# Network forward pass: convolution/state-space mixer, expert layer, feed-forward, two attentions

A Trainium2 kernel in Tile, and a series of changes to it. Each change is traced through the code, then its result is given.

Weights come from `wall` in chunks of eight 128 by 128 tiles, which `_load` brings in on the sync queue and `_split` turns into F32R high and low parts; `wtile` hands the tiles out strictly in the order of `self.pos`. `mm3` forms each product from three matmuls per tile, and `linear`, `pair` and `linear_cut` collect it in PSUM banks, tagged `mm` by default, before an evacuation function runs; in `linear` and `pair`, `flush` issues the work queued on `self.later` whose wait is 0 just before that evacuation. In `mixer` the 31-tap convolution puts two taps on the TensorEngine in `cacc` banks and spreads the others over ScalarE, GpSimd and VectorE, while the state-space generator `ssd` is stepped between projections. `gate` then scales and normalises `ys` and writes the split result to `yH` and `yL` for the output projection. Tile derives semaphores and slot reuse from the order in which the code writes and reads each tile.

## The inputs

The reference program's inputs, by name, type and shape:

~~~text
x: float32 [1, 256, 1024]
meta_tokens: float32 [16, 1024]
norm_mix_w: float32 [1, 1024]
w_in: float32 [1, 1024, 5136]
ssd_conv_w: float32 [1, 4, 2048]
ssd_conv_b: float32 [1, 2048]
ssd_dt_bias: float32 [1, 16]
ssd_A_log: float32 [1, 16]
ssd_D: float32 [1, 16]
ssd_norm_w: float32 [1, 1024]
conf_conv_w: float32 [1, 31, 1024]
conf_conv_b: float32 [1, 1024]
conf_ln_g: float32 [1, 1024]
conf_ln_b: float32 [1, 1024]
w_out: float32 [1, 2048, 1024]
norm_ffn_w: float32 [1, 1024]
peer_w_query: float32 [1, 1024, 2048]
peer_sub_keys_1: float32 [1, 8, 128, 128]
peer_sub_keys_2: float32 [1, 8, 128, 128]
peer_w_down: float32 [1, 16384, 1024]
peer_w_up: float32 [1, 16384, 1024]
norm_final_w: float32 [1024]
meta_tokens_2: float32 [16, 1024]
rel_bias_2: float32 [32, 16]
ln_ffn1_2: float32 [2, 1024]
ffn1_wi_2: float32 [2, 1024, 5632]
ffn1_wo_2: float32 [2, 2816, 1024]
ln_mix_2: float32 [2, 1024]
w_out_2: float32 [2, 1024, 1024]
ln_ffn2_2: float32 [2, 1024]
ffn2_wi_2: float32 [2, 1024, 5632]
ffn2_wo_2: float32 [2, 2816, 1024]
a_w_in_2: float32 [1, 1024, 3072]
a_qk_norm_2: float32 [1, 2, 64]
a_lambda_2: float32 [1, 4, 64]
a_subln_2: float32 [1, 128]
b_w_in_2: float32 [1, 1024, 584]
b_latent_norm_2: float32 [1, 2, 256]
b_w_uq_2: float32 [1, 256, 4608]
b_q_norm_2: float32 [1, 256]
b_w_uv_2: float32 [1, 16, 256, 64]
c_w_in_2: float32 [0, 1024, 1280]
c_qk_norm_2: float32 [0, 2, 64]
c_sinks_2: float32 [0, 16]
~~~

## The kernel

This version passes the check below. Parts that the changes do not touch are left out, as marked.

~~~python
from contextlib import ExitStack, contextmanager
import numpy as np
import concourse.bass as bass
import concourse.tile as tile
from concourse import mybir
F32 = mybir.dt.float32
F32R = mybir.dt.float32r
I32 = mybir.dt.int32
U32 = mybir.dt.uint32
AF = mybir.ActivationFunctionType
ALU = mybir.AluOpType
AX = mybir.AxisListType
PSUM = bass.MemoryType.PSUM
DRAM = bass.MemoryType.DRAM
P = 128
D = 1024
KD = D // P
S = 256
M = 16
T = M + S
DFF = 2816
KF = DFF // P
NEG = -1e30
GONE = -3e38
TPC = 8
HALF = 4
RB = 3
HB = 5
CUT = 3
LAST = 4
N1 = 4
NPOOL = 7
CONV_LATER = 1200
SHARE_A = 0.7
R0 = 271
PITCH = 320
AT = 64
NPAD = 64
OPAD = 80
QPAD = 112
EPAD = 80
GPADS = (368, 496, 368, 496)
RW = 400
VEC = {}
NVEC = 0
def _vec(name, n):
    global NVEC
    VEC[name] = (NVEC, n)
    NVEC += n
# ... lines 50 to 56 left out
def _tiles(w):
    k, m = w.shape
    return w.reshape(k // P, P, m // P, P).transpose(2, 0, 1, 3).reshape(-1, P, P)
def _tiles_cut(w, at):
    t = _tiles(w)
    kt = w.shape[0] // P
    a = t[: CUT * kt].reshape(CUT, kt, P, P)
    return np.concatenate([a[:, :at].reshape(-1, P, P), a[:, at:].reshape(-1, P, P), t[CUT * kt :]], 0)
def _cols(v):
    return np.ascontiguousarray(v.reshape(-1, P).T)
def weight_tiles(a):
    w_in = a["w_in"][0]
    z, xbc, dt, ca, cg = (w_in[:, 0:1024], w_in[:, 1024:3072], w_in[:, 3072:3088], w_in[:, 3088:4112], w_in[:, 4112:])
    out = []
    def pairs(x, y):
        n = x.shape[1] // P
        tx, ty = _tiles(x), _tiles(y)
        return np.stack([tx.reshape(n, -1, P, P), ty.reshape(n, -1, P, P)], 1).reshape(-1, P, P)
    cp = pairs(ca, cg)
    out.append(cp[: 16 * N1])
    out.append(_tiles(xbc))
    pad = np.zeros((D, P), np.float32)
    pad[:, :16] = dt
# ... lines 80 to 90 left out
    for l in range(2):
# ... lines 92 to 113 left out
        out.append(_tiles(a["ffn2_wo_2"][l]))
    n = sum(len(o) for o in out)
    if n % TPC:
        out.append(np.zeros((-n % TPC, P, P), np.float32))
    al = np.concatenate(out, 0)
    return np.ascontiguousarray(al.reshape(-1, TPC, P, P).transpose(0, 2, 1, 3)).reshape(-1, P, TPC * P)
def vectors(a):
    v = np.zeros((P, NVEC), np.float32)
    def put(name, x):
        o, n = VEC[name]
        v[: x.shape[0], o : o + n] = x
# ... lines 125 to 141 left out
    put("qk0", np.tile(a["a_qk_norm_2"][0, 0], 2)[:, None])
    put("qk1", np.tile(a["a_qk_norm_2"][0, 1], 2)[:, None])
# ... lines 144 to 162 left out
def buckets():
    rel = np.arange(RW) - R0
    n = np.abs(rel)
    large = np.full(RW, 8)
    for lo in (12, 16, 23, 32, 46, 64, 91):
        large += n >= lo
    b = np.where(rel > 0, 16, 0) + np.where(n < 8, n, large)
    return (np.arange(32)[:, None] == b[None, :]).astype(np.float32)
# ... lines 171 to 181 left out
class Net:
    def __init__(self, tc, ctx, I, out, dump=None):
        self.tc, self.nc, self.I, self.out = tc, tc.nc, I, out
        self.dump = dump or (lambda name, ap: None)
        nc = self.nc
        self.per = ctx.enter_context(tc.tile_pool(name="per", bufs=1))
        self.wp = ctx.enter_context(tc.tile_pool(name="wp", bufs=1))
        self.tp = ctx.enter_context(tc.tile_pool(name="tp", bufs=1))
        self.dr = ctx.enter_context(tc.tile_pool(name="dr", bufs=1, space=DRAM))
        per = self.per
        self.vecs = per.tile([P, NVEC], F32, name="vecs")
        nc.sync.dma_start(out=self.vecs[:, :KD], in_=I["vecs"][:, :KD])
        self.cst = per.tile([P, 7 * P], F32, name="cst")
# ... lines 195 to 202 left out
        self.ones = per.tile([P, P], F32, name="ones")
        nc.vector.memset(self.ones, 1.0)
        self.eps = {}
        for e in (1e-5, 1e-6):
            t = per.tile([P, 1], F32, name="eps%d" % len(self.eps))
            nc.vector.memset(t, e)
            self.eps[e] = t
        warm = per.tile([P, 1], F32, name="warm")
        nc.scalar.activation(out=warm, in_=self.eps[1e-5], func=AF.Sqrt)
        self.h = per.tile([P, KD, T], F32, name="h")
        per.tile([P, 48], F32, name="upad")
        u = [per.tile([P, KD * PITCH], F32R, name=n) for n in ("uH", "uL")]
        per.tile([P, 80], F32, name="wpad")
# ... lines 216 to 223 left out
        self.turn = 0.0
        self.share = 0.0
        self.factor = None
        self.over = ExitStack()
        self.later = []
    def behind(self, eng):
        return self.tc.issue_after(next(i for i in reversed(self.nc.cur_bb.bb.instructions) if i.engine == eng.engine))
    def vec(self, name, i=0, n=1):
        o, _ = VEC[name]
        return self.vecs[:, o + i : o + i + n]
    def bank(self, tag="mm"):
        return self.ps.tile([P, 512], F32, name=tag, tag=tag, bufs=self.banks[tag])
    @contextmanager
    def psum(self, mm, ax, acc):
        with self.tc.tile_pool(name="ps", bufs=1, space=PSUM) as self.ps:
            self.banks = {"mm": mm, "ax": ax, "acc": acc}
            yield
    def t_(self, tag, bufs=2, n=T, dt=F32):
        return self.tp.tile([P, n], dt, name=tag, tag=tag, bufs=bufs)
    def _load(self, c):
        t = self.wp.tile([P, TPC, P], F32, name="raw", tag="raw", bufs=RB)
        self.nc.sync.dma_start(out=t.rearrange("p t m -> p (t m)"), in_=self.I["wall"][c])
        self.raw[c] = t
    def load_to(self, n):
        while self.loaded < min(n, self.nchunk):
            self._load(self.loaded)
            self.loaded += 1
    def _split(self, g):
        nc = self.nc
        w = self.raw[g // 2][:, (g % 2) * HALF : (g % 2) * HALF + HALF]
        H = self.wp.tile([P, HALF, P], F32R, name="wH", tag="wH", bufs=HB)
        L = self.wp.tile([P, HALF, P], F32R, name="wL", tag="wL", bufs=HB)
        nc.scalar.activation(out=H, in_=w, func=AF.Copy)
        self.turn += self.share
        eng = nc.vector
        if self.turn >= 1.0:
# ... lines 260 to 265 left out
    def wtile(self):
        g, i = divmod(self.pos, HALF)
        self.pos += 1
        self.load_to(g // 2 + RB)
        while self.split < min(g + HB - 1, 2 * self.nchunk) and self.split // 2 < self.loaded:
            self._split(self.split)
            self.split += 1
        self.hl.pop(g - 1, None)
        H, L = self.hl[g]
        return H[:, i], L[:, i]
    def mm3(self, ps, x, kt, a=0, b=None):
        mm = self.nc.tensor.matmul
        for k in range(a, kt if b is None else b):
            H, L = self.wtile()
            xH, xL = x(k)
            mm(ps, H, xH, start=(k == 0), stop=False)
            mm(ps, H, xL, start=False, stop=False)
            mm(ps, L, xH, start=False, stop=(k == kt - 1))
    def flush(self, all=False):
        todo, self.later = self.later, []
        for wait, f in todo:
            if wait and not all:
                self.later.append((wait - 1, f))
            else:
                f()
    def linear(self, mt, kt, x, n, evac, tags=("mm",)):
        for m in range(mt):
            ps = self.bank(tags[m % len(tags)])[:, :n]
            self.mm3(ps, x, kt)
            self.flush()
            evac(m, ps)
    def linear_cut(self, mt, kt, at, x, n, evac):
        ps = [self.bank()[:, :n] for _ in range(CUT)]
        for m in range(CUT):
            self.mm3(ps[m], x, kt, 0, at)
        for m in range(CUT):
            self.mm3(ps[m], x, kt, at, kt)
            evac(m, ps[m])
        self.linear(mt - CUT, kt, x, n, lambda m, p: evac(m + CUT, p))
    def pair(self, mt, kt, x, n, evac, second="mm"):
        for m in range(mt):
            a = self.bank()[:, :n]
            self.mm3(a, x, kt)
            b = self.bank(second)[:, :n]
            self.mm3(b, x, kt)
            self.flush()
            evac(m, a, b)
    def hilo(self, H, L, src, scale=1.0):
        nc = self.nc
        nc.scalar.activation(out=H, in_=src, func=AF.Copy, scale=scale)
        if isinstance(scale, float) and scale == 1.0:
            nc.vector.tensor_tensor(out=L, in0=src, in1=H.bitcast(F32), op=ALU.subtract)
        else:
            nc.vector.scalar_tensor_tensor(out=L, in0=src, scalar=scale, in1=H.bitcast(F32), op0=ALU.mult, op1=ALU.subtract)
    def root(self, out, src, scale, eps):
        self.nc.scalar.activation(out=out, in_=src, func=AF.Sqrt, scale=scale, bias=self.eps[eps][: src.shape[0]])
        self.nc.vector.reciprocal(out=out, in_=out)
    def head_sum(self, out, sel, sq, start, stop, wait=0):
        nc = self.nc
        n = sq.shape[-1]
        H, L = (self.bp.tile([P, n], F32R, name=t, bufs=2) for t in ("sqH", "sqL"))
        nc.scalar.activation(out=H, in_=sq, func=AF.Copy)
        nc.gpsimd.tensor_tensor(out=L, in0=sq, in1=H.bitcast(F32), op=ALU.subtract)
        def products():
            nc.tensor.matmul(out, sel, H, start=start, stop=False)
            nc.tensor.matmul(out, sel, L, start=False, stop=stop)
        self.later.append((wait, products))
    def u(self, a=0, b=T):
        if a == M and b == T:
            return lambda k: (self.vH[:, k], self.vL[:, k])
        return lambda k: (self.uH[:, k, a:b], self.uL[:, k, a:b])
    def norm_begin(self, wname, a=0, b=T):
        self.nw, self.na, self.nb = wname, a, b
        self.ssq = self.t_("ssq", 2)
    def norm_tile(self, d):
# ... lines 341 to 343 left out
        if d == 0:
            nc.scalar.activation(out=self.ssq[:, a:b], in_=src, func=AF.Square)
        else:
            sq = self.t_("sq", 3)
            nc.scalar.activation(out=sq[:, a:b], in_=src, func=AF.Square)
            nc.gpsimd.tensor_tensor(out=self.ssq[:, a:b], in0=self.ssq[:, a:b], in1=sq[:, a:b], op=ALU.add)
    def norm_end(self, eps, r=None):
        a, b = self.na, self.nb
        ps = self.bank("ax")[:, : b - a]
        self.nc.tensor.matmul(ps, self.ones, self.ssq[:, a:b], start=True, stop=True)
        if r is None:
            r = self.t_("rstd", 2)
        self.root(r[:, a:b], ps, 1.0 / D, eps)
        return r
    def bias_scratch(self, pool):
        nc = self.nc
        row = self.dr.tile([16, RW], F32, name="brow")
        self.bdram = self.dr.tile([P, 16 * RW], F32, name="bdram")
        hot = pool.tile([P, RW + 16], F32, name="hot", tag="xa", bufs=2)
        nc.scalar.dma_start(out=hot[:32], in_=self.I["hot"])
        yield
        ps = self.bank("ax")
        nc.tensor.matmul(ps[:16, :RW], hot[:32, RW:], hot[:32, :RW], start=True, stop=True)
        vb = pool.tile([16, RW], F32, name="vb")
        nc.scalar.activation(out=vb, in_=ps[:16, :RW], func=AF.Copy)
        nc.scalar.dma_start(out=row, in_=vb)
        nc.scalar.dma_start(out=self.bdram, in_=bass.AP(tensor=row.tensor, offset=row.offset, ap=[[0, P], [1, 16 * RW]]))
    def bias_load(self, pool):
        nc = self.nc
        def view(n, q0, k, hs=slice(0, 16)):
            off = R0 - q0 + hs.start * RW
            return bass.AP(tensor=self.bdram.tensor, offset=self.bdram.offset + off, ap=[[16 * RW - 1, n], [RW, hs.stop - hs.start], [1, k]])
        self.b1 = pool.tile([P, 16, 144], F32, name="b1")
        self.b2 = pool.tile([P, 16, T], F32, name="b2")
        self.b0 = pool.tile([M, 16, M], F32, name="b0")
        def piece(m):
            if m >= 8:
                return
            hs = slice(2 * m, 2 * m + 2)
            with self.behind(nc.sync):
                if m == 0:
                    nc.sync.dma_start(out=self.b0, in_=view(M, 0, M))
# ... lines 386 to 390 left out
    def mixer(self):
        nc = self.nc
        h = self.h
        with ExitStack() as ctx:
            self.share = 0.2
            self.norm_begin("norm_mix")
            for d in range(KD):
                self.norm_tile(d)
            pool = ctx.enter_context(self.tc.tile_pool(name="mx", bufs=1))
            cin = pool.tile([P, KD, 14 + T], F32, name="cin")
            nc.gpsimd.memset(cin[:, :, :14], 0.0)
            cy = pool.tile([P, KD, S], F32, name="cy")
            yH, yL = self.vH, self.vL
            xs = pool.tile([P, 16, T], F32, name="xs")
            sz = pool.tile([P, KD, S], F32, name="sz")
            NU = 2
            pool.tile([P, NPAD], F32, name="npad")
            nH = pool.tile([P, KD, PITCH], F32R, name="nH")[:, :, :T]
            nL = pool.tile([P, KD, PITCH], F32R, name="nL")[:, :, :T]
            un = lambda a=0, b=T: lambda k: (nH[:, k, a:b], nL[:, k, a:b])
            r = None
            def scaled():
                nonlocal r
                r = self.norm_end(1e-5)
                for d in range(KD):
                    t = self.t_("t", 2)
                    nc.vector.scalar_tensor_tensor(out=t, in0=h[:, d], scalar=self.vec("norm_mix", d), in1=r, op0=ALU.mult, op1=ALU.mult)
                    nc.scalar.activation(out=nH[:, d], in_=t, func=AF.Copy)
                    (nc.gpsimd if d % 2 else nc.vector).tensor_tensor(out=nL[:, d], in0=t, in1=nH[:, d].bitcast(F32), op=ALU.subtract)
            def conf0(m, a, b):
                if m == 0:
                    scaled()
                g = self.t_("g", 2)
                nc.vector.tensor_tensor(out=g, in0=b, in1=r, op=ALU.mult)
                nc.scalar.activation(out=g, in_=g, func=AF.Sigmoid)
                nc.vector.tensor_tensor(out=cin[:, m, 14:], in0=a, in1=r, op=ALU.mult)
                nc.gpsimd.tensor_tensor(out=cin[:, m, 14:], in0=cin[:, m, 14:], in1=g, op=ALU.mult)
            def conf(m, a, b):
                g = self.t_("g", 2)
                nc.scalar.activation(out=g, in_=b, func=AF.Sigmoid)
                nc.vector.tensor_tensor(out=cin[:, m, 14:], in0=a, in1=g, op=ALU.mult)
            NPE = 2
            cacc = {}
            def conv_pe(m):
                if m % 2 == 0:
                    cacc[m // 2] = self.bank("acc")
                ps = cacc[m // 2][:, m % 2 * S : m % 2 * S + S]
                for k in range(NPE):
                    dg = pool.tile([P, P], F32, name="dg", bufs=4)
                    nc.scalar.activation(out=dg, in_=self.ident, func=AF.Copy, scale=self.vec("cw_c", m * 31 + k))
                    nc.tensor.matmul(ps, dg, cin[:, m, k : k + S], start=(k == 0), stop=(k == NPE - 1))
            cp = {}
            def conv(ms):
                for k in range(NPE, 31):
                    for m in ms:
                        w = self.vec("cw_c", m * 31 + k)
                        src = cin[:, m, k : k + S]
                        acc = cacc[m // 2][:, m % 2 * S : m % 2 * S + S]
                        if k == NPE:
                            cp[m] = pool.tile([P, S], F32, name="cp", bufs=4)
                            nc.scalar.activation(out=cp[m], in_=src, func=AF.Identity, scale=w, bias=self.vec("cb_c", m))
                        elif k < NPE + NPOOL:
                            t2 = pool.tile([P, S], F32, name="t2", bufs=4)
                            nc.scalar.activation(out=t2, in_=src, func=AF.Copy, scale=w)
                            nc.gpsimd.tensor_tensor(out=cp[m], in0=cp[m], in1=t2, op=ALU.add)
                        else:
                            nc.vector.scalar_tensor_tensor(out=acc, in0=src, scalar=w, in1=acc, op0=ALU.mult, op1=ALU.add)
                for m in ms:
                    nc.vector.tensor_tensor(out=cy[:, m], in0=cacc[m // 2][:, m % 2 * S : m % 2 * S + S], in1=cp[m], op=ALU.add)
            def xbc(m, ps):
                acc = pool.tile([P, RW + 16], F32, name="xa", bufs=2)[:, :T]
                nc.scalar.activation(out=acc, in_=ps, func=AF.Identity, scale=self.vec("cw_x", 4 * m + 3), bias=self.vec("cb_x", m))
                for k in range(3):
                    n = 3 - k
                    nc.vector.scalar_tensor_tensor(out=acc[:, n:], in0=ps[:, : T - n], scalar=self.vec("cw_x", 4 * m + k), in1=acc[:, n:], op0=ALU.mult, op1=ALU.add)
                nc.scalar.activation(out=xs[:, m], in_=acc, func=AF.Silu)
            self.pair(NU, KD, self.u(), T, conf0)
            def conf1(m):
                self.pair(1, KD, un(), T, lambda _, a, b: conf(m, a, b))
                conv_pe(m)
            for m in range(NU):
                conv_pe(m)
            for m in range(NU, N1):
                conf1(m)
            with self.tc.high_priority(-CONV_LATER):
                for m in range(0, N1, 2):
                    conv((m, m + 1))
            self.share = SHARE_A
            self.linear(16, KD, un(), T, xbc)
            bs = self.bias_scratch(pool)
            next(bs)
            dt = pool.tile([16, T], F32, name="dt")
            dta = pool.tile([16, T], F32, name="dta")
            def dtf(m, ps):
                ab = pool.tile([16, T], F32, name="dab")
                nc.vector.tensor_scalar(out=dt, in0=ps[:16], scalar1=self.vec("dtb")[:16], scalar2=None, op0=ALU.add)
                nc.vector.scalar_tensor_tensor(out=ab, in0=dt, scalar=-1.0, in1=dt, op0=ALU.mult, op1=ALU.max)
                nc.scalar.activation(out=ab, in_=ab, func=AF.Exp, scale=-1.0)
                nc.scalar.activation(out=ab, in_=ab, func=AF.Ln, bias=1.0)
                nc.vector.scalar_tensor_tensor(out=dt, in0=dt, scalar=0.0, in1=ab, op0=ALU.max, op1=ALU.add)
                an = pool.tile([P, RW + 16], F32, name="an", tag="xa", bufs=2)[:16, :1]
                nc.scalar.activation(out=an, in_=self.vec("alog")[:16], func=AF.Exp)
                nc.vector.tensor_scalar(out=dta, in0=dt, scalar1=an, scalar2=-1.0, op0=ALU.mult, op1=ALU.mult)
            self.linear(1, KD, un(), T, dtf)
            def zf(m, ps):
                nc.scalar.activation(out=sz[:, m], in_=ps, func=AF.Copy)
            def z2(c):
                self.linear(2, KD, un(M, T), S, lambda m, ps: zf(m + 2 * c, ps))
            ys = pool.tile([P, KD, S], F32, name="ys")
            def gate(q):
                ds = range(4 * q, 4 * q + 4)
                for d in ds:
                    nc.vector.scalar_tensor_tensor(out=ys[:, d], in0=xs[:, d, M:], scalar=self.vec("ssd_D", d), in1=ys[:, d], op0=ALU.mult, op1=ALU.add)
                    nc.scalar.activation(out=sz[:, d], in_=sz[:, d], func=AF.Silu)
                    nc.gpsimd.tensor_tensor(out=ys[:, d], in0=ys[:, d], in1=sz[:, d], op=ALU.mult)
                ps = self.bank("ax")[:2, :S]
                for d in ds:
                    sq = self.t_("sq", 3)[:, :S]
                    nc.scalar.activation(out=sq, in_=ys[:, d], func=AF.Square)
                    i = d // 2 - 2 * q
                    nc.tensor.matmul(ps, self.band1[:, 15 - i : 17 - i], sq, start=(d == ds[0]), stop=(d == ds[-1]))
                rg = pool.tile([P, S], F32, name="rg", bufs=1)
                nc.gpsimd.memset(rg, 0.0)
                self.root(rg[:2], ps, 1.0 / 256, 1e-5)
                ps = self.bank("ax")
                for i in range(2):
                    nc.tensor.matmul(ps[:, i * S : i * S + S], self.ident[:, i : i + 1].to_broadcast([P, P]), rg, start=True, stop=True)
                for d in ds:
                    i = d // 2 - 2 * q
                    nc.vector.scalar_tensor_tensor(out=ys[:, d], in0=ys[:, d], scalar=self.vec("ssd_nw", d), in1=ps[:, i * S : i * S + S], op0=ALU.mult, op1=ALU.mult)
                    self.hilo(yH[:, d], yL[:, d], ys[:, d])
            with self.tc.tile_pool(name="sd", bufs=1) as sp:
                sd = self.ssd(sp, xs, dt, dta, ys)
                rest = [(conf1, m) for m in range(N1, 8)] + [(z2, c) for c in range(4)]
                for c, n in enumerate((2, 2, 1, 1, 0, 1, 1)):
                    next(sd, None)
                    if c == 3:
                        next(bs, None)
                    if c == 5:
                        gate(0)
                    for f, m in [rest.pop(0) for _ in range(n)]:
                        f(m)
                        if f is conf1 and m % 2:
                            with self.tc.high_priority(-CONV_LATER):
                                conv((m - 1, m))
                for _ in sd:
                    pass
                gate(1)
            pool = ctx.enter_context(self.tc.tile_pool(name="my", bufs=1))
            pool.tile([P, 64], F32, name="cpad")
            cH = pool.tile([P, KD, S], F32R, name="cH")
            cL = pool.tile([P, KD, S], F32R, name="cL")
            def layer_norm():
                mean = pool.tile([P, S], F32, name="mean")
                ps = self.bank("ax")[:, :S]
                for d in range(KD):
                    nc.tensor.matmul(ps, self.ones, cy[:, d], start=(d == 0), stop=(d == KD - 1))
                nc.scalar.activation(out=mean, in_=ps, func=AF.Copy, scale=1.0 / D)
                ps = self.bank("ax")[:, :S]
                for d in range(KD):
                    nc.vector.tensor_tensor(out=cy[:, d], in0=cy[:, d], in1=mean, op=ALU.subtract)
                    sq = self.t_("sq", 3)[:, :S]
                    nc.scalar.activation(out=sq, in_=cy[:, d], func=AF.Square)
                    nc.tensor.matmul(ps, self.ones, sq, start=(d == 0), stop=(d == KD - 1))
                rs = pool.tile([P, S], F32, name="rs")
                self.root(rs, ps, 1.0 / D, 1e-5)
                for d in range(KD):
# ... lines 558 to 560 left out
                    self.hilo(cH[:, d], cL[:, d], cy[:, d])
            self.dump("ys", ys)
            layer_norm()
            def add(m, ps):
                nc.vector.tensor_tensor(out=h[:, m, M:], in0=ps, in1=h[:, m, M:], op=ALU.add)
            self.linear_cut(8, KD, 4, lambda k: (yH[:, k], yL[:, k]), S, add)
            self.norm_begin("norm_ffn", M, T)
            def add2(m, ps):
                add(m, ps)
                self.norm_tile(m)
            self.linear(8, KD, lambda k: (cH[:, k], cL[:, k]), S, add2)
            self.dump("hA", h)
    def ssd(self, pool, xs, dt, dta, ys):
        nc = self.nc
        prev = pool.tile([P, 16, 64], F32, name="prev")
        span = ((0, M), (M, P), (M + P, P))
        V = {}
        def prep(c):
# ... lines 579 to 583 left out
            tk = pool.tile([P, 2, 16], F32, name="tk", bufs=3)
# ... lines 585 to 589 left out
            acs = pool.tile([P, 16], F32, name="acs", bufs=3)
            nc.vector.tensor_copy(out=acs[:L], in_=ps[:L, :16])
            wst = None
            if c < 2:
                wst = pool.tile([P, 16], F32, name="wst", bufs=2)
# ... lines 595 to 597 left out
            if c < 2:
# ... lines 599 to 601 left out
                bt = pool.tile([P, 4, P], F32, name="bt", bufs=2)
                nc.scalar.activation(out=bt[:L].rearrange("p g n -> p (g n)"), in_=ps[:L], func=AF.Copy)
            if c:
# ... lines 605 to 607 left out
                cb = pool.tile([P, 4, P], F32, name="cb", bufs=2)
                nc.vector.tensor_tensor(out=cb, in0=ps.rearrange("p (g l) -> p g l", l=P), in1=self.tri[:, None, :].to_broadcast([P, 4, P]), op=ALU.mult)
            V[c] = tk, acs, wst, bt, cb
        def front(c, q):
# ... lines 612 to 620 left out
            if c:
                xdt = pool.tile([P, 8, 64], F32, name="xdt", bufs=2)
                nc.vector.tensor_tensor(out=xdt, in0=v, in1=tk[:, 1, hs, None].to_broadcast([P, 8, 64]), op=ALU.mult)
            if c < 2:
                xst = pool.tile([P, 8, 64], F32, name="xst", bufs=2)
                nc.vector.tensor_tensor(out=xst[:L], in0=v, in1=wst[:L, hs, None].to_broadcast([L, 8, 64]), op=ALU.mult)
            if c:
                A = pool.tile([P, 8, P], F32, name="A", bufs=2)
                Mt = pool.tile([P, 8, P], F32, name="Mt", bufs=2)
# ... lines 630 to 639 left out
                if c < 2:
                    cd = pool.tile([P, 8], F32, name="cd", bufs=2)
# ... lines 642 to 651 left out
        def outp(c, q):
# ... lines 653 to 655 left out
            for i in range(4):
                for e in range(2):
# ... lines 658 to 660 left out
                    nc.tensor.matmul(o, prev[:, 8 * q + hh], A[:, hh], start=False, stop=True)
            nc.scalar.activation(out=ys[:, 4 * q : 4 * q + 4, a - M : a - M + L], in_=ps.rearrange("p (i l) -> p i l", l=P), func=AF.Copy)
        def state(c, q):
            L = span[c][1]
# ... lines 665 to 677 left out
        for q in range(2):
            front(0, q)
            state(0, q)
        yield
        prep(1)
        prep(2)
        front(1, 0)
        yield
        front(1, 1)
        outp(1, 0)
        state(1, 0)
        yield
        front(2, 0)
        outp(1, 1)
        state(1, 1)
        yield
        front(2, 1)
        yield
        outp(2, 0)
        yield
        outp(2, 1)
    def peer(self):
        nc = self.nc
        h = self.h
        NT = P
        with ExitStack() as ctx:
            pool = ctx.enter_context(self.tc.tile_pool(name="pr", bufs=1))
            buf = pool.tile([P, NT, S], F32, name="buf")
            hd_ = self.dr.tile([P, KD, S], F32, name="hd")
            sel = [self.t_("g", 2)[:, :S] for _ in range(2)]
            gsel = self.t_("ssq", 2)[:, :S]
            rows = lambda a, b: buf[:, a:b].rearrange("p a b -> p (a b)")
            sc = rows(112, 128).rearrange("p (t m k) -> p t m k", t=2, k=P)
            keys = rows(104, 112).rearrange("p (h w k) -> p h w k", w=2, k=P)
# ... lines 712 to 715 left out
            def carve(*shape):
                nonlocal at
                n = int(np.prod(shape))
                v = small[:, at : at + n]
                at += n
                if len(shape) == 1:
                    return v
                names = "abcd"[: len(shape)]
                return v.rearrange("p (%s) -> p %s" % (" ".join(names), " ".join(names)), **{c: k for c, k in zip(names[1:], shape[1:])})
            self.over.enter_context(self.psum(3, 1, 4))
            r = None
            def qf(m, ps):
                nonlocal r
                if r is None:
                    r = self.norm_end(1e-5)[:, M:]
                q = buf[:, 100 + m % 4]
                nc.vector.tensor_tensor(out=q, in0=ps, in1=r, op=ALU.mult)
                def scores():
                    p2 = self.bank("ax")
                    for tt in range(2):
                        nc.tensor.matmul(p2[:, tt * P : (tt + 1) * P], q[:, tt * P : (tt + 1) * P], keys[:, m // 2, m % 2], start=True, stop=True)
                    nc.scalar.activation(out=sc[:, :, m], in_=p2[:, :S].rearrange("p (t k) -> p t k", k=P), func=AF.Copy)
                self.later.append((0, scores))
            self.linear(16, KD, self.u(M), S, qf)
            nc.scalar.dma_start(out=hd_, in_=h[:, :, M:])
            for d in range(KD):
# ... lines 742 to 754 left out
            def top16(val, idx, src):
                nc.vector.max(out=val[:, :8], in_=src)
                nc.vector.max_index(out=idx[:, :8], in_max=val[:, :8], in_values=src)
                nc.vector.match_replace(out=src, in_to_replace=val[:, :8], in_values=src, imm_value=GONE)
                nc.vector.max(out=val[:, 8:], in_=src)
                nc.vector.max_index(out=idx[:, 8:], in_max=val[:, 8:], in_values=src)
            def route(tt):
                iu, tpu = ii.bitcast(U32), tpo.bitcast(U32)
                for hd in range(8):
                    for w in range(2):
                        top16(v[:, hd, w], iu[:, hd, w], sc[:, tt, 2 * hd + w])
                        yield
                nc.vector.tensor_copy(out=fi, in_=iu)
                nc.vector.tensor_scalar(out=fi[:, :, 0], in0=fi[:, :, 0], scalar1=128.0, scalar2=None, op0=ALU.mult)
                for dst, src in ((cand, v), (cidx, fi)):
                    o = 0
                    for r0, r1, n in ((0, 1, 16), (1, 2, 8), (2, 4, 5), (4, 8, 3), (8, 16, 1)):
# ... lines 772 to 776 left out
                        o += k * n
                    yield
                for hd in range(8):
                    top16(tv[:, hd], tpu[:, hd], cand[:, hd])
                    if hd % 2:
                        yield
                nc.vector.tensor_copy(out=tpf, in_=tpu)
                for q in range(8):
                    qs = slice(q, q + 1)
                    nc.vector.tensor_tensor(out=hot[:, q], in0=tpf[:, q, :, None].to_broadcast([P, 16, 54]), in1=self.iota[:, None, :54].to_broadcast([P, 16, 54]), op=ALU.is_equal)
                    nc.vector.tensor_tensor(out=hot[:, q], in0=hot[:, q], in1=cidx[:, q, None, :].to_broadcast([P, 16, 54]), op=ALU.mult)
                    yield
                    nc.vector.tensor_reduce(out=tpf[:, q], in_=hot[:, q], axis=AX.X, op=ALU.add)
                    yield
                nc.vector.tensor_tensor(out=fi[:, :, 0], in0=tv, in1=tv[:, :, 0:1].to_broadcast([P, 8, 16]), op=ALU.subtract)
                nc.scalar.activation(out=fi[:, :, 0], in_=fi[:, :, 0], func=AF.Exp)
# ... lines 793 to 803 left out
                nc.vector.tensor_copy(out=e[:, 128:256].rearrange("p (h j) -> p h j", j=16), in_=i2)
                yield
                ts = slice(tt * P, (tt + 1) * P)
                p2 = self.bank("ax")
# ... lines 808 to 812 left out
                nc.vector.tensor_copy(out=gsel[:, ts], in_=p2[:, 256:384])
                yield
            flat = h.rearrange("p d t -> p (d t)")
            oh = [flat[:, 1024 * i : 1024 * (i + 1)].rearrange("p (t w k) -> p t w k", w=2, k=P) for i in range(2)]
# ... lines 817 to 839 left out
            def value(r, ps):
                n = 4 * done
                if n < S:
                    nc.scalar.activation(out=buf[:, r, n:], in_=ps[:, n:], func=AF.Gelu)
                if n:
                    t = self.t_("t", 2)
                    nc.scalar.activation(out=t[:, :n], in_=ps[:, :n], func=AF.Gelu)
                    (nc.gpsimd if r % 2 else nc.vector).tensor_tensor(out=buf[:, r, :n], in0=t[:, :n], in1=buf[:, r, :n], op=ALU.mult)
            self.share = 0.5
            for r_ in range(NT):
                self.linear(1, KD, self.u(M), S, lambda m, ps: value(r_, ps))
                pace += 1.5
                while pace >= 1:
                    pace -= 1
                    while work:
                        try:
                            next(work[0])
                            break
                        except StopIteration:
                            work.pop(0)
                if r_ >= 60:
                    assert not work
                    if pend >= 0 and done < S // 4:
                        gates(pend, r_ + 1)
                        done += 1
# ... lines 865 to 867 left out
            assert done == S // 4, done
            self.share = 0.0
            y = [self.bank("acc") for _ in range(4)]
            N0 = NT - LAST
            def act(r):
                i = r % LAST if r < N0 else LAST + r - N0
                t = self.uH[:, i, AT:], self.uL[:, i, AT:]
                self.hilo(*t, buf[:, r])
                acts[r] = t
            def add(r, d):
                H, L = self.wtile()
                o = y[d // 2][:, (d % 2) * S : (d % 2 + 1) * S]
                aH, aL = acts[r]
                for i, (a, b) in enumerate(((H, aH), (H, aL), (L, aH))):
                    nc.tensor.matmul(o, a, b, start=(r == 0 and d % 2 == 0 and i == 0), stop=(r == NT - 1 and i == 2), skip_group_check=True)
                return o
            acts = {}
            act(0)
            act(1)
            for r in range(N0):
                if r + 2 < N0:
                    act(r + 2)
                if N0 - 3 * LAST <= r < N0 and (N0 - r) % 3 == 0:
                    act(NT - (N0 - r) // 3)
                for d in range(KD):
                    add(r, d)
                if r == 4:
                    nc.scalar.dma_start(out=h[:, :, M:], in_=hd_)
                    nc.scalar.dma_start(out=h[:, :, :M], in_=self.I["mt2"])
                    w2 = pool.tile([P, KD], F32, name="w2")
# ... lines 898 to 903 left out
            def u(d):
                self.hilo(self.uH[:, d, M:T], self.uL[:, d, M:T], h[:, d, M:], w2[:, d : d + 1])
            for d in range(KD):
# ... lines 907 to 912 left out
                for t, scale in ((q[0], 1.0), (q[1], self.vec("norm_fin", d))):
                    sq = self.t_("sq", 3)[:, :S] if d else t
                    nc.scalar.activation(out=sq, in_=o, func=AF.Square, scale=scale)
                    if d:
                        nc.gpsimd.tensor_tensor(out=t, in0=t, in1=sq, op=ALU.add)
# ... lines 918 to 920 left out
            def factor():
# ... lines 922 to 930 left out
                nc.vector.tensor_tensor(out=rn[:, M:], in0=t, in1=r, op=ALU.mult)
                with self.tc.high_priority(-600):
                    for d in range(KD):
                        nc.vector.scalar_tensor_tensor(out=h[:, d, M:], in0=h[:, d, M:], scalar=self.vec("norm_fin", d), in1=r, op0=ALU.mult, op1=ALU.mult)
# ... lines 935 to 937 left out
    def ffn(self, nxt, final=False, lo=0, each=None, pad=GPADS[0]):
        nc = self.nc
        with self.tc.tile_pool(name="ff", bufs=1) as pool:
            n = T - lo
            w = 512 if n > S else S
            pool.tile([P, pad], F32, name="gpad")
            gH = pool.tile([P, KF, w], F32R, name="gH")[:, :, :n]
            gL = pool.tile([P, KF, w], F32R, name="gL")[:, :, :n]
            r = None
            def act(m, a, b):
                nonlocal r
                if r is None:
                    r = (self.factor or (lambda: self.norm_end(1e-6)))()[:, lo:]
                    self.factor = None
                s = self.t_("g", 2, n)
# ... lines 953 to 963 left out
            def add(m, ps):
                nc.vector.scalar_tensor_tensor(out=self.h[:, m, lo:], in0=ps, scalar=0.5, in1=self.h[:, m, lo:], op0=ALU.mult, op1=ALU.add)
                if nxt:
                    self.norm_tile(m)
                if final:
                    nc.sync.dma_start(out=self.out[:, m], in_=self.h[:, m, M:])
            self.linear(8, KF, lambda k: (gH[:, k], gL[:, k]), n, add)
    def proj_out(self, oH, oL, nxt, lo=0):
        self.norm_begin(nxt, lo)
        def add(m, ps):
            self.nc.vector.tensor_tensor(out=self.h[:, m, lo:], in0=ps, in1=self.h[:, m, lo:], op=ALU.add)
            self.norm_tile(m)
        self.linear_cut(8, KD, 6, lambda k: (oH[:, k], oL[:, k]), T - lo, add)
    QT = ((0, M, M), (M, P, 144), (144, P, T))
    PIECES = ((0, 72), (72, 72), (144, P))
    def pieces(self, n):
        return [p for p in self.PIECES if p[0] < n]
    def token_root(self, pool, ps, nh, scale, mul):
        nc = self.nc
        ss = pool.tile([16, T], F32, name="ss", bufs=1)
        nc.vector.tensor_copy(out=ss[:nh], in_=ps)
        p2 = self.bank("ax")
        for g, (a, n, _) in enumerate(self.QT):
            nc.tensor.transpose(p2[:n, g * nh : (g + 1) * nh], ss[:nh, a : a + n], self.ident[:nh, :nh])
        rq = pool.tile([P, 3, nh], F32, name="rq", bufs=2)
# ... lines 989 to 995 left out
    def attn_a(self, nxt):
        nc = self.nc
        with ExitStack() as ctx:
            pool = ctx.enter_context(self.tc.tile_pool(name="aa", bufs=1))
            lm = pool.tile([P, 4], F32, name="lm")
# ... lines 1001 to 1007 left out
            nlam = pool.tile([P, 1], F32, name="nlam")
            nc.vector.tensor_tensor(out=nlam, in0=lm[:, 3:4], in1=lm[:, 2:3], op=ALU.subtract)
            nc.vector.tensor_scalar(out=nlam, in0=nlam, scalar1=-(0.8 - 0.6), scalar2=None, op0=ALU.add)
            w01 = pool.tile([P, 2], F32, name="w01")
            nc.vector.tensor_scalar(out=w01, in0=self.halfm, scalar1=self.vec("qk0"), scalar2=self.vec("qk1"), op0=ALU.mult, op1=ALU.mult)
            wsub = pool.tile([P, 1], F32, name="wsub")
            nc.vector.tensor_scalar(out=wsub, in0=self.vec("subln"), scalar1=0.8, scalar2=None, op0=ALU.mult)
            kz = pool.tile([P, 8, 2, T], F32, name="kz")
            qq = pool.tile([P, 8, T], F32, name="qq")
            vt = pool.tile([P, 3, 8, P], F32, name="vt")
            r = None
            pk = self.bank("acc")[:16, :T]
            def kf(m, ps):
                nonlocal r
                if r is None:
                    r = self.norm_end(1e-6)
                nc.vector.tensor_tensor(out=kz[:, m, 0], in0=ps, in1=r, op=ALU.mult)
                sq = self.t_("sq", 3)
                nc.scalar.activation(out=sq, in_=kz[:, m, 0], func=AF.Square)
                self.head_sum(pk, self.bands[:, 1, 14 - 2 * m : 30 - 2 * m], sq, m == 0, m == 7, 0)
            self.linear(8, KD, self.u(), T, kf)
            rk = pool.tile([P, T], F32, name="rk")
            nc.gpsimd.memset(rk, 0.0)
            self.later.append((0, lambda: self.root(rk[:16], pk, 1.0 / 64, 1e-6)))
            def kscale(m):
                p2 = self.bank("ax")[:, :T]
                for i in range(2):
                    nc.tensor.matmul(p2[64 * i : 64 * i + 64], self.ident[:, 2 * m + i : 2 * m + i + 1].to_broadcast([P, 64]), rk, start=True, stop=True)
                for i in (1, 0):
                    nc.vector.scalar_tensor_tensor(out=kz[:, m, i], in0=kz[:, m, 0], scalar=w01[:, i : i + 1], in1=p2, op0=ALU.mult, op1=ALU.mult)
            pq = self.bank("acc")[:16, :T]
            def qf(m, ps):
                if m:
                    kscale(m - 1)
                nc.vector.tensor_tensor(out=qq[:, m], in0=ps, in1=r, op=ALU.mult)
                sq = self.t_("sq", 3)
                nc.scalar.activation(out=sq, in_=qq[:, m], func=AF.Square)
                self.head_sum(pq, self.bands[:, 1, 14 - 2 * m : 30 - 2 * m], sq, m == 0, m == 7, 0)
# ... lines 1046 to 1057 left out
            pool.tile([P, OPAD], F32, name="opad")
            oH = pool.tile([P, 8, PITCH], F32R, name="oH")[:, :, :T]
            oL = pool.tile([P, 8, PITCH], F32R, name="oL")[:, :, :T]
            def tail(items):
                on = [pool.tile([P, 4, P], F32, name="on", bufs=4) for _ in items]
                so = pool.tile([P, 3, 4], F32, name="so", bufs=2)
# ... lines 1064 to 1078 left out
            def meta(h0):
                po[0] = self.bank()
                for i in range(4):
                    nc.tensor.matmul(po[0][:M, i * P : (i + 1) * P], pt0[:, h0 + i], vt[:M, 0, h0 + i], start=True, stop=True)
            po = {}
            def logits(g, hd):
                a, n, nk = self.QT[g]
                bt = self.b1 if g == 1 else self.b2
                lg = pool.tile([P, 2, T], F32, name="lg", bufs=4)
# ... lines 1088 to 1092 left out
            def attend(g, hd, lg):
# ... lines 1094 to 1097 left out
                st = pool.tile([P, 2, 2], F32, name="st", bufs=4)
# ... lines 1099 to 1108 left out
                pt = pool.tile([P, 3, P], F32, name="pt", bufs=2)
# ... lines 1110 to 1133 left out
    def meta_p(self, pool, qq, kz, rq, nlam):
# ... lines 1135 to 1140 left out
        lg = pool.tile([M, 16, M], F32, name="lg0")
        st = pool.tile([M, 2, 16], F32, name="st0")
# ... lines 1143 to 1159 left out
        pt = pool.tile([M, 8, M], F32, name="pt0")
        nc.scalar.activation(out=pt.rearrange("p h k -> p (h k)"), in_=p2[:M, :128], func=AF.Copy)
        return pt
    def attn_b(self, nxt):
        nc = self.nc
        with ExitStack() as ctx:
            pool = ctx.enter_context(self.tc.tile_pool(name="ab", bufs=1))
            uv = pool.tile([P, 2048], F32, name="uv")
            nc.scalar.dma_start(out=uv, in_=self.I["uv"])
            ckv = pool.tile([P, 2, T], F32, name="ckv")
            cq = pool.tile([P, 2, T], F32, name="cq")
            pool.tile([P, QPAD], F32, name="qpad")
            qH = pool.tile([P, 2, PITCH], F32R, name="qH")[:, :, :T]
            qL = pool.tile([P, 2, PITCH], F32R, name="qL")[:, :, :T]
            kix = pool.tile([P, 2, T], F32, name="kix")
            wix = pool.tile([8, T], F32, name="wix")
            qi = pool.tile([P, 4, T], F32, name="qi")
            vt = pool.tile([P, 3, 1024], F32, name="vt")
            pool.tile([P, EPAD], F32, name="epad")
            oH = pool.tile([P, 8, S], F32R, name="oH")
            oL = pool.tile([P, 8, S], F32R, name="oL")
# ... lines 1181 to 1220 left out
            wt = pool.tile([P, 2, 8], F32, name="wt")
# ... lines 1222 to 1226 left out
            def qif(m, ps):
                nc.scalar.activation(out=qi[:, m], in_=ps, func=AF.Copy)
# ... lines 1229 to 1231 left out
            for g in (1, 2):
                a, n, nk = self.QT[g]
                sc = pool.tile([P, T], F32, name="sc", bufs=1)
# ... lines 1235 to 1244 left out
                wk = pool.tile([P, T], F32, name="wk", bufs=2)
                m8 = pool.tile([P, 8], F32, name="m8", bufs=2)
# ... lines 1247 to 1260 left out
            def query(hd):
                if hd % 8 == 0:
                    pqs[hd // 8] = self.bank("acc")[:8, :T]
                t = pool.tile([P, 2, T], F32, name="qa", bufs=10 + QS)
                qa[hd] = t
                sqs = []
                def qaf(m, ps):
                    nc.scalar.activation(out=t[:, m], in_=ps, func=AF.Copy, scale=self.vec("q_norm", m))
                    sq = self.t_("sq", 3)
                    nc.scalar.activation(out=sq, in_=ps, func=AF.Square)
                    sqs.append(sq)
# ... lines 1272 to 1275 left out
            QS = 2
# ... lines 1277 to 1284 left out
            def logits(g, hh, rq):
# ... lines 1286 to 1290 left out
                lg = pool.tile([P, T], F32, name="lg", bufs=4)
                nc.vector.scalar_tensor_tensor(out=lg[:, :nk], in0=ps[:, :nk], scalar=rq[:, g, hh % 8 : hh % 8 + 1], in1=bt[:, hh, :nk], op0=ALU.mult, op1=ALU.add)
                return lg
            def attend(g, hh, lg, po):
# ... lines 1295 to 1297 left out
                st = pool.tile([P, 2], F32, name="st", bufs=6)
# ... lines 1299 to 1305 left out
                pt = pool.tile([P, 3, P], F32, name="pt", bufs=3)
# ... lines 1307 to 1335 left out
    def second(self):
        self.share = 0.0
        with self.tc.tile_pool(name="bp", bufs=1) as bp:
            self.bp = bp
            self.bands = bp.tile([P, 2, 32], F32R, name="bands")
# ... lines 1341 to 1356 left out
def first_weights():
    return 8 * 16 + 16 * 8 + 8 + 64 + 64 + 64 + 128 + 2 * 1024
def build(tc, I, out, dump=None, start=None, stop=None):
    with ExitStack() as ctx:
# ... lines 1361 to 1369 left out
        if start == "C":
            with net.psum(4, 2, 2), tc.tile_pool(name="bs", bufs=1) as bs:
# ... lines 1372 to 1389 left out
def kernel(**inputs):
# ... lines 1391 to 1395 left out
    for name, a in data.items():
        arrays[f"in_{name}_dram"] = a
        aps[name] = nc.dram_tensor(f"in_{name}_dram", a.shape, mybir.dt.from_np(a.dtype), kind="ExternalInput").ap()
    out = nc.dram_tensor("out_0_dram", (P, KD, S), F32, kind="ExternalOutput").ap()
# ... lines 1400 to 1405 left out
~~~

## The check

Each version is built for the chip and then run in the instruction-level simulator with its race detector on. The run must end, and the outputs must be finite and agree with the reference within bounds. A version can fail by a data race (a PSUM bank conflict among them), a semaphore race, a deadlock, NaN or inf, wrong values, a read of memory that it has not written, or a refusal by the build. The simulator fills memory that was never written with NaN and refuses most reads of bytes that still belong to an earlier tile. Tile gives a tile its slot at its first write; tiles of one tag take their slots in the order in which the code first writes them, while other ready work may be reordered; a deadlock over slots is found when the kernel is built.

## Change 1, to the kernel above

~~~diff
--- before.py
+++ after.py
@@ -467,16 +467,17 @@
             self.pair(NU, KD, self.u(), T, conf0)
             def conf1(m):
                 self.pair(1, KD, un(), T, lambda _, a, b: conf(m, a, b))
-                conv_pe(m)
+                self.later.append((0, lambda: conv_pe(m)))
             for m in range(NU):
-                conv_pe(m)
+                self.later.append((0, lambda m=m: conv_pe(m)))
             for m in range(NU, N1):
                 conf1(m)
+            self.share = SHARE_A
+            self.linear(1, KD, un(), T, xbc)
             with self.tc.high_priority(-CONV_LATER):
                 for m in range(0, N1, 2):
                     conv((m, m + 1))
-            self.share = SHARE_A
-            self.linear(16, KD, un(), T, xbc)
+            self.linear(15, KD, un(), T, lambda m, ps: xbc(m + 1, ps))
             bs = self.bias_scratch(pool)
             next(bs)
             dt = pool.tile([16, T], F32, name="dt")
@@ -499,19 +500,22 @@
             ys = pool.tile([P, KD, S], F32, name="ys")
             def gate(q):
                 ds = range(4 * q, 4 * q + 4)
+                sqs = []
                 for d in ds:
                     nc.vector.scalar_tensor_tensor(out=ys[:, d], in0=xs[:, d, M:], scalar=self.vec("ssd_D", d), in1=ys[:, d], op0=ALU.mult, op1=ALU.add)
                     nc.scalar.activation(out=sz[:, d], in_=sz[:, d], func=AF.Silu)
                     nc.gpsimd.tensor_tensor(out=ys[:, d], in0=ys[:, d], in1=sz[:, d], op=ALU.mult)
+                    sqs.append(pool.tile([P, S], F32, name="t2", bufs=4))
+                    nc.scalar.activation(out=sqs[-1], in_=ys[:, d], func=AF.Square)
+                yield
                 ps = self.bank("ax")[:2, :S]
-                for d in ds:
-                    sq = self.t_("sq", 3)[:, :S]
-                    nc.scalar.activation(out=sq, in_=ys[:, d], func=AF.Square)
+                for d, sq in zip(ds, sqs):
                     i = d // 2 - 2 * q
                     nc.tensor.matmul(ps, self.band1[:, 15 - i : 17 - i], sq, start=(d == ds[0]), stop=(d == ds[-1]))
                 rg = pool.tile([P, S], F32, name="rg", bufs=1)
                 nc.gpsimd.memset(rg, 0.0)
                 self.root(rg[:2], ps, 1.0 / 256, 1e-5)
+                yield
                 ps = self.bank("ax")
                 for i in range(2):
                     nc.tensor.matmul(ps[:, i * S : i * S + S], self.ident[:, i : i + 1].to_broadcast([P, P]), rg, start=True, stop=True)
@@ -522,20 +526,34 @@
             with self.tc.tile_pool(name="sd", bufs=1) as sp:
                 sd = self.ssd(sp, xs, dt, dta, ys)
                 rest = [(conf1, m) for m in range(N1, 8)] + [(z2, c) for c in range(4)]
-                for c, n in enumerate((2, 2, 1, 1, 0, 1, 1)):
+                gs = [gate(0), gate(1)]
+                due = []
+                def run(n):
+                    for f, m in [rest.pop(0) for _ in range(n)]:
+                        f(m)
+                        for ms in due:
+                            with self.tc.high_priority(-CONV_LATER):
+                                conv(ms)
+                        due.clear()
+                        if f is conf1 and m % 2:
+                            due.append((m - 1, m))
+                run(1)
+                for c, n in enumerate((1, 2, 1, 1, 0, 1)):
                     next(sd, None)
                     if c == 3:
                         next(bs, None)
                     if c == 5:
-                        gate(0)
-                    for f, m in [rest.pop(0) for _ in range(n)]:
-                        f(m)
-                        if f is conf1 and m % 2:
-                            with self.tc.high_priority(-CONV_LATER):
-                                conv((m - 1, m))
+                        next(gs[0])
+                    run(n)
+                next(sd, None)
+                next(gs[0])
                 for _ in sd:
                     pass
-                gate(1)
+                next(gs[1])
+                next(gs[0], None)
+                run(len(rest))
+                next(gs[1])
+                next(gs[1], None)
             pool = ctx.enter_context(self.tc.tile_pool(name="my", bufs=1))
             pool.tile([P, 64], F32, name="cpad")
             cH = pool.tile([P, KD, S], F32R, name="cH")
~~~

The change queues `conv_pe` on `self.later`, splits the `xbc` projection in two, delays `conv` through `due`, and turns `gate` into a generator advanced in three steps. Two things are to be checked: whether each `conv_pe(m)` is flushed before the `conv` that reads its half of `cacc`, and whether `z2` has written `sz[:, 4:8]` before the first step of `gate(1)`.

Every queued entry has wait 0, and `flush` issues it after the next projection's matmuls. `conf1(2)` flushes `conv_pe(0)` and `conv_pe(1)`, `conf1(3)` flushes `conv_pe(2)`, and `self.linear(1, KD, un(), T, xbc)` flushes `conv_pe(3)`, all ahead of the first two `conv` calls. Later `due` holds (4, 5) until `conf1(6)` has flushed `conv_pe(5)`, and (6, 7) until `z2(0)` has flushed `conv_pe(7)`. Each half of `cacc` is written before `conv` reads it.

`rest` has eight entries: four `conf1`, then four `z2`. `run(1)` takes one and the trips take 1 + 2 + 1 + 1 + 0 + 1 = 6, so the last to run is `z2(2)`, which writes `sz[:, 4]` and `sz[:, 5]`. `z2(3)`, which writes slices 6 and 7, is still in the list.

`next(gs[1])` stands before `run(len(rest))`. Its first step applies `Silu` in place to `sz[:, d]` for d = 4 to 7. At d = 6 the activation reads a slice of `sz` with no write before it; the write by `z2(3)` is issued later and cannot serve this read.

Verdict: it reads memory that it has not written, or goes out of bounds.

Result: the version read memory that it had not written, or went out of bounds.

~~~text
RuntimeError: Attempt to read data for sbuf tensor sz_143 (id: 29) accessed memory that's uninitialized
~~~

## Change 2, to the kernel above

~~~diff
--- before.py
+++ after.py
@@ -499,19 +499,22 @@
             ys = pool.tile([P, KD, S], F32, name="ys")
             def gate(q):
                 ds = range(4 * q, 4 * q + 4)
+                sqs = []
                 for d in ds:
                     nc.vector.scalar_tensor_tensor(out=ys[:, d], in0=xs[:, d, M:], scalar=self.vec("ssd_D", d), in1=ys[:, d], op0=ALU.mult, op1=ALU.add)
                     nc.scalar.activation(out=sz[:, d], in_=sz[:, d], func=AF.Silu)
                     nc.gpsimd.tensor_tensor(out=ys[:, d], in0=ys[:, d], in1=sz[:, d], op=ALU.mult)
+                    sqs.append(pool.tile([P, S], F32, name="t2", bufs=4))
+                    nc.scalar.activation(out=sqs[-1], in_=ys[:, d], func=AF.Square)
+                yield
                 ps = self.bank("ax")[:2, :S]
-                for d in ds:
-                    sq = self.t_("sq", 3)[:, :S]
-                    nc.scalar.activation(out=sq, in_=ys[:, d], func=AF.Square)
+                for d, sq in zip(ds, sqs):
                     i = d // 2 - 2 * q
                     nc.tensor.matmul(ps, self.band1[:, 15 - i : 17 - i], sq, start=(d == ds[0]), stop=(d == ds[-1]))
                 rg = pool.tile([P, S], F32, name="rg", bufs=1)
                 nc.gpsimd.memset(rg, 0.0)
                 self.root(rg[:2], ps, 1.0 / 256, 1e-5)
+                yield
                 ps = self.bank("ax")
                 for i in range(2):
                     nc.tensor.matmul(ps[:, i * S : i * S + S], self.ident[:, i : i + 1].to_broadcast([P, P]), rg, start=True, stop=True)
@@ -522,20 +525,34 @@
             with self.tc.tile_pool(name="sd", bufs=1) as sp:
                 sd = self.ssd(sp, xs, dt, dta, ys)
                 rest = [(conf1, m) for m in range(N1, 8)] + [(z2, c) for c in range(4)]
-                for c, n in enumerate((2, 2, 1, 1, 0, 1, 1)):
+                gs = [gate(0), gate(1)]
+                due = []
+                def run(n):
+                    for f, m in [rest.pop(0) for _ in range(n)]:
+                        f(m)
+                        for ms in due:
+                            with self.tc.high_priority(-CONV_LATER):
+                                conv(ms)
+                        due.clear()
+                        if f is conf1 and m % 2:
+                            due.append((m - 1, m))
+                run(1)
+                for c, n in enumerate((1, 2, 1, 1, 0, 1)):
                     next(sd, None)
                     if c == 3:
                         next(bs, None)
                     if c == 5:
-                        gate(0)
-                    for f, m in [rest.pop(0) for _ in range(n)]:
-                        f(m)
-                        if f is conf1 and m % 2:
-                            with self.tc.high_priority(-CONV_LATER):
-                                conv((m - 1, m))
+                        next(gs[0])
+                    run(n)
+                next(sd, None)
+                next(gs[0])
+                run(len(rest))
                 for _ in sd:
                     pass
-                gate(1)
+                next(gs[1])
+                next(gs[0], None)
+                next(gs[1])
+                next(gs[1], None)
             pool = ctx.enter_context(self.tc.tile_pool(name="my", bufs=1))
             pool.tile([P, 64], F32, name="cpad")
             cH = pool.tile([P, KD, S], F32R, name="cH")
~~~

The change makes `gate` a generator advanced in three steps, keeps its squares in `t2` tiles, and issues the entries of `rest` through `run`, which delays `conv` through `due`. Two things are to be checked: whether the `z2` calls write each slice of `sz` before the `gate` step that reads it, and whether `t2` and `rg` slots are released in the order in which `conv` and `gate` need them.

`rest` holds `conf1(4)` to `conf1(7)` and `z2(0)` to `z2(3)`. `run(1)` takes one, and trips of 1, 2, 1, 1, 0 and 1 take six: `z2(0)` runs at `c == 2`, `z2(1)` at `c == 3`, `z2(2)` at `c == 5`. `z2(c)` writes `sz[:, 2c]` and `sz[:, 2c + 1]`, so slices 0 to 3 exist when `next(gs[0])` comes at `c == 5`. `run(len(rest))` then issues `z2(3)` ahead of the first `next(gs[1])`, so slices 4 to 7 exist as well. Each generator gets three `next` calls and reaches its `hilo` lines.

The last `conv`, (6, 7), is issued after `z2(0)`, so all `t2` writes of `conv` precede those of `gate`, and `conv` needs nothing that `gate` makes. The four squares of `gate(0)` fill the four slots, and its second step reads them before `gate(1)` writes its four.

`rg` has one slot. `gate(0)` fills it in its second step and reads it in its third, at `next(gs[0], None)`; `gate(1)` reaches its `memset` only in the following call. Delaying `conv((4, 5))` past `conv_pe(6)` keeps `cacc[2]` and `cacc[3]` live together, but the kernel already holds `cacc[0]` and `cacc[1]` together before its first `conv`, so the `acc` slots suffice. No wait closes a circle.

Verdict: it passes the check.

Result: the version passed the check.

## Change 3, on top of change 2

~~~diff
--- before.py
+++ after.py
@@ -467,16 +467,17 @@
             self.pair(NU, KD, self.u(), T, conf0)
             def conf1(m):
                 self.pair(1, KD, un(), T, lambda _, a, b: conf(m, a, b))
-                conv_pe(m)
+                self.later.append((0, lambda: conv_pe(m)))
             for m in range(NU):
-                conv_pe(m)
+                self.later.append((0, lambda m=m: conv_pe(m)))
             for m in range(NU, N1):
                 conf1(m)
+            self.share = SHARE_A
+            self.linear(1, KD, un(), T, xbc)
             with self.tc.high_priority(-CONV_LATER):
                 for m in range(0, N1, 2):
                     conv((m, m + 1))
-            self.share = SHARE_A
-            self.linear(16, KD, un(), T, xbc)
+            self.linear(15, KD, un(), T, lambda m, ps: xbc(m + 1, ps))
             bs = self.bias_scratch(pool)
             next(bs)
             dt = pool.tile([16, T], F32, name="dt")
@@ -542,17 +543,15 @@
                     if c == 3:
                         next(bs, None)
                     if c == 5:
-                        next(gs[0])
-                    run(n)
-                next(sd, None)
-                next(gs[0])
-                run(len(rest))
+                        gate(0)
+                    for f, m in [rest.pop(0) for _ in range(n)]:
+                        f(m)
+                        if f is conf1 and m % 2:
+                            with self.tc.high_priority(-CONV_LATER):
+                                conv((m - 1, m))
                 for _ in sd:
                     pass
-                next(gs[1])
-                next(gs[0], None)
-                next(gs[1])
-                next(gs[1], None)
+                gate(1)
             pool = ctx.enter_context(self.tc.tile_pool(name="my", bufs=1))
             pool.tile([P, 64], F32, name="cpad")
             cH = pool.tile([P, KD, S], F32R, name="cH")
~~~

The change queues `conv_pe` on `self.later`, splits the `xbc` projection in two, and replaces the stepped use of `gs` and `run` with direct calls to `gate` and an inline loop over `rest`. Two things are to be checked: whether the body of `gate` is executed for both halves so that `yH` and `yL` are written, and whether each `conv_pe(m)` is flushed before `conv` reads its half of `cacc`.

`gate` keeps the two `yield` lines of the version it starts from, and `gate(0)` and `gate(1)` only build generators that nothing advances; `gs` is unused too. No half of `yH` or `yL` is written, although `linear_cut` reads both. That is one fault, lying after the loop and after `layer_norm()`. Another is that `run(1)` and six pops leave `z2(3)` in `rest`, so its 16 tiles are left to the next projection.

For the first four tiles the flushes suffice: `self.linear(1, KD, un(), T, xbc)` issues `conv_pe(3)` before `conv((0, 1))` and `conv((2, 3))`. In trip `c == 0` the entry is `conf1(5)`. The `flush` inside its `pair` issues `conv_pe(4)`, which takes a new `acc` bank for `cacc[2]` and writes columns 0 to 255. `conf1(5)` then queues `conv_pe(5)` and returns, and the inline loop calls `conv((4, 5))` at once.

From k = 9 that call reads `in1=acc` for m = 5, columns 256 to 511 of the bank. `conv_pe(5)` is flushed only within `conf1(6)`, so this `acc` half is read unwritten, in the first trip and well ahead of `linear_cut`.

Verdict: it reads memory that it has not written, or goes out of bounds.

Result: the version read memory that it had not written, or went out of bounds.

~~~text
RuntimeError: Attempt to read data for psum tensor acc_1584 (id: 40) accessed memory that's uninitialized
~~~

## Change 4, on top of change 2

~~~diff
--- before.py
+++ after.py
@@ -467,16 +467,17 @@
             self.pair(NU, KD, self.u(), T, conf0)
             def conf1(m):
                 self.pair(1, KD, un(), T, lambda _, a, b: conf(m, a, b))
-                conv_pe(m)
+                self.later.append((0, lambda: conv_pe(m)))
             for m in range(NU):
-                conv_pe(m)
+                self.later.append((0, lambda m=m: conv_pe(m)))
             for m in range(NU, N1):
                 conf1(m)
+            self.share = SHARE_A
+            self.linear(1, KD, un(), T, xbc)
             with self.tc.high_priority(-CONV_LATER):
                 for m in range(0, N1, 2):
                     conv((m, m + 1))
-            self.share = SHARE_A
-            self.linear(16, KD, un(), T, xbc)
+            self.linear(15, KD, un(), T, lambda m, ps: xbc(m + 1, ps))
             bs = self.bias_scratch(pool)
             next(bs)
             dt = pool.tile([16, T], F32, name="dt")
@@ -551,6 +552,7 @@
                     pass
                 next(gs[1])
                 next(gs[0], None)
+                run(len(rest))
                 next(gs[1])
                 next(gs[1], None)
             pool = ctx.enter_context(self.tc.tile_pool(name="my", bufs=1))
~~~

The change queues `conv_pe` on `self.later`, splits the `xbc` projection into one tile and fifteen around the first `conv` calls, and adds a second `run(len(rest))` between the last steps of the gates. Two things are to be checked: whether each `conv_pe(m)` is flushed before the `conv` that reads its half of `cacc`, and whether every entry of `rest` runs exactly once, before its results are read.

Queued entries have wait 0, so the next `linear` or `pair` issues them. `conf1(2)` flushes `conv_pe(0)` and `conv_pe(1)`, `conf1(3)` flushes `conv_pe(2)`, and the one-tile xbc call flushes `conv_pe(3)`; then come `conv((0, 1))` and `conv((2, 3))`. In `run`, (4, 5) leaves `due` after `conf1(6)`, whose `flush` issued `conv_pe(5)`, and (6, 7) leaves after `z2(0)`, which flushed `conv_pe(7)`. The odd half's `start=True` shares a bank with the finished even half, but by the Trainium skill's page on PSUM it clears status bits there, not data. Every half is filled before its `conv`.

The xbc calls take 1 + 15 tiles with indices 0 and 1 to 15, so `xs` is complete and `self.pos` keeps step. `rest` has eight entries; `run(1)` and the trips take 1 + 6, and the first `run(len(rest))` takes `z2(3)` before `next(gs[1])` reads `sz[:, 4]` to `sz[:, 7]`. `z2(0)` and `z2(1)` precede `next(gs[0])` at `c == 5`. The added `run(len(rest))` is `run(0)` and pops nothing, so each entry runs once.

Verdict: it passes the check.

Result: the version passed the check.
